# A change to a kernel

A Trainium2 kernel in raw Bass. Each change is traced through the code before it is run; then its result is given, and at the end why.

## The inputs

From the reference program:

~~~python
D_MODEL = 2048
BATCH = 1
SEQ = 256
DEPTH = 1
BRANCH_WIDTH = 1024
N_BRANCHES = 3
BLOCK_Q = 128
NORM_EPS = 1e-6
DA_HEADS = 8
DA_HEAD_DIM = 64
DA_V_DIM = 2 * DA_HEAD_DIM
ML_HEADS = 4
ML_QK_DIM = 128
ML_V_DIM = 256
ML_CONV = 4
ML_CHUNK = 64
ML_QK_WIDTH = 2 * ML_HEADS * ML_QK_DIM
DSA_HEADS = 8
DSA_LATENT = 256
DSA_V_DIM = 128
IDX_HEADS = 16
IDX_DIM = 64
IDX_TOPK_MAX = 256
IN_SPLITS = (
    DA_HEADS * 2 * DA_HEAD_DIM,
    DA_HEADS * 2 * DA_HEAD_DIM,
    DA_HEADS * DA_V_DIM,
    BRANCH_WIDTH,
    ML_QK_WIDTH,
    ML_HEADS * ML_V_DIM,
    2 * ML_HEADS,
    BRANCH_WIDTH,
    BRANCH_WIDTH,
    DSA_HEADS * DSA_LATENT,
    DSA_LATENT,
    IDX_HEADS * IDX_DIM,
    IDX_DIM,
    IDX_HEADS,
    BRANCH_WIDTH,
    N_BRANCHES * D_MODEL,
)
N_IN = sum(IN_SPLITS)
kernel_name = "hybrid_diffattn_mlstm_dsa_gated"
_drawn_inputs = setup_inputs
def setup_inputs(seed: int = 0) -> dict:
    key = jax.random.key(seed)
    ks = jax.random.split(key, 16)
    nrm = jax.random.normal
    f32 = jnp.float32
    x = nrm(ks[0], (BATCH, SEQ, D_MODEL), f32)
    pre_norm_g = 1.0 + 0.02 * nrm(ks[1], (DEPTH, D_MODEL), f32)
    w_in = nrm(ks[2], (DEPTH, D_MODEL, N_IN), f32) * (D_MODEL ** -0.5)
    da_lambda = 0.1 * nrm(ks[3], (DEPTH, 4, DA_HEAD_DIM), f32)
    da_norm_g = 1.0 + 0.02 * nrm(ks[4], (DEPTH, DA_V_DIM), f32)
    ml_conv_w = nrm(ks[5], (DEPTH, ML_CONV, ML_QK_WIDTH), f32) * (ML_CONV ** -0.5)
    ml_conv_b = 0.02 * nrm(ks[6], (DEPTH, ML_QK_WIDTH), f32)
    base = jnp.stack([jnp.zeros((ML_HEADS,), f32), jnp.linspace(3.0, 6.0, ML_HEADS, dtype=f32)])
    ml_gate_b = base[None] + 0.1 * nrm(ks[7], (DEPTH, 2, ML_HEADS), f32)
    ml_norm_g = 1.0 + 0.02 * nrm(ks[8], (DEPTH, ML_V_DIM), f32)
    dsa_kv_norm_g = 1.0 + 0.02 * nrm(ks[9], (DEPTH, DSA_LATENT), f32)
    dsa_ik_norm_g = 1.0 + 0.02 * nrm(ks[10], (DEPTH, IDX_DIM), f32)
    dsa_w_uv = nrm(ks[11], (DEPTH, DSA_HEADS, DSA_LATENT, DSA_V_DIM), f32) * (DSA_LATENT ** -0.5)
    w_branch = nrm(ks[12], (DEPTH, N_BRANCHES, BRANCH_WIDTH, D_MODEL), f32) * (BRANCH_WIDTH ** -0.5)
    w_out = nrm(ks[13], (DEPTH, D_MODEL, D_MODEL), f32) * (D_MODEL ** -0.5)
    post_norm_g = 1.0 + 0.02 * nrm(ks[14], (DEPTH, D_MODEL), f32)
    return {"x": x, "pre_norm_g": pre_norm_g, "w_in": w_in, "da_lambda": da_lambda,
            "da_norm_g": da_norm_g, "ml_conv_w": ml_conv_w, "ml_conv_b": ml_conv_b,
            "ml_gate_b": ml_gate_b, "ml_norm_g": ml_norm_g, "dsa_kv_norm_g": dsa_kv_norm_g,
            "dsa_ik_norm_g": dsa_ik_norm_g, "dsa_w_uv": dsa_w_uv, "w_branch": w_branch,
            "w_out": w_out, "post_norm_g": post_norm_g}
def setup_inputs(seed=0):
    import zlib
    import numpy as np
    out = dict(_drawn_inputs(seed))
    spreads = {}
    factors = {'da_lambda': 8.0,
     'da_norm_g': 4.81,
     'ml_conv_b': 8.0,
     'ml_norm_g': 7.666,
     'dsa_kv_norm_g': 8.0,
     'dsa_ik_norm_g': 3.815,
     'post_norm_g': 3.942}
    for name, (base, spread) in spreads.items():
        noise = np.random.default_rng([zlib.crc32(name.encode()), seed]).standard_normal(out[name].shape)
        drawn = base * np.exp(spread * noise) if base else spread * noise
        out[name] = __import__('jax').numpy.asarray(drawn.astype(out[name].dtype))
    for name, factor in factors.items():
        out[name] = (out[name] * factor).astype(out[name].dtype)
    return out
~~~

## The kernel

This version passes the check below. Parts that the changes do not touch are left out, as marked.

~~~python
import math
from contextlib import ExitStack
import concourse.bass as bass
from concourse import mybir
F32 = mybir.dt.float32
F32R = mybir.dt.float32r
ALU = mybir.AluOpType
ACT = mybir.ActivationFunctionType
AX = mybir.AxisListType
P = 128
D_MODEL = 2048
SEQ = 256
TILES = SEQ // P
KT = D_MODEL // P
WIDTH = 1024
YT = WIDTH // P
BRANCHES = 3
EPS = 1e-6
LAM_INIT = 0.8 - 0.6 * math.exp(0.0)
DA_HEADS, DA_DIM, DA_V = 8, 64, 128
ML_HEADS, ML_QK, ML_V, ML_CONV = 4, 128, 256, 4
DSA_HEADS, DSA_LATENT, DSA_V = 8, 256, 128
IDX_HEADS, IDX_DIM, TOPK = 16, 64, SEQ // 4
COL_A = 0
COL_ML_QKV = 4096
COL_ML_IF = 6144
COL_ML_OZ = 6152
COL_DSA_Q = 8200
COL_DSA_KV = 10248
COL_IQ = 10504
COL_IK = 11528
COL_DSA_Z = 11608
COL_GATES = 12632
KV0, IK0, IW0, IF0, SMALL = 0, 256, 320, 336, 344
X_LOADS = 8
X_COLS = D_MODEL // X_LOADS
GROUP = 512
UNIT_KT = 2
RING = 4
AHEAD = 4
FULL_UNITS = KT // UNIT_KT
HALF_UNITS = YT // UNIT_KT
IDX_TURNS = 2
IQ_TURN = 2
LATE = SEQ - TOPK
MASKED = -1e38
TAKEN = -3e38
class Part:
    def __init__(self, unit0, group0, turns, units, groups):
        self.unit0, self.group0, self.turns, self.units, self.groups = unit0, group0, turns, units, groups
    def unit(self, i, k):
        return i * self.units + (self.unit0 + k)
    def group(self, i, k):
        return i * self.groups + (self.group0 + k)
    def next(self, turns, units, groups):
        return Part(self.unit0 + self.turns * self.units, self.group0 + self.turns * self.groups,
                    turns, units, groups)
PA0 = Part(0, 0, 1, 2 * FULL_UNITS, 2)
PS = PA0.next(1, FULL_UNITS, 1)
PA1 = PS.next(1, 2 * FULL_UNITS, 2)
PA = PA1.next(2, 2 * FULL_UNITS, 2)
PB = PA.next(4, 2 * FULL_UNITS, 2)
PC = PB.next(4, 2 * FULL_UNITS, 2)
PAIR_UNITS = FULL_UNITS + HALF_UNITS
PP = [PC.next(4, PAIR_UNITS, 2)]
PV = PP[0].next(1, 2, 2)
PP.append(PV.next(4, PAIR_UNITS, 2))
PP.append(PP[1].next(4, PAIR_UNITS, 2))
PO = PP[2].next(1, 4 * FULL_UNITS, 4)
ALL_UNITS = PO.unit0 + PO.units
LAST_KEPT = RING
def landed_count(part, i, k):
    use = (part.unit0 + k) // RING
    small0, small1 = PS.unit0 // RING, PA1.unit0 // RING
    small_uses = min(max(use + 1 - small0, 0), small1 - small0)
    return i * (16 * part.units // RING) + (16 * (use + 1) + 32 * small_uses)
def unit_width(part, k):
    return SMALL if PS.unit0 <= part.unit0 + k < PA1.unit0 else GROUP
class Steps:
    def __init__(self, engine, sem):
        self.engine, self.sem, self.base, self.k, self.per, self.i = engine, sem, 0, 0, 0, 0
    def enter(self, i, per):
        self.base, self.i, self.per, self.k = self.base + self.k, i, per, 0
    def leave(self, turns):
        assert self.k == self.per, (self.k, self.per)
        self.base, self.k, self.per, self.i = self.base + turns * self.per, 0, 0, 0
    def step(self, instruction):
        self.k += 1
        instruction.then_inc(self.sem, 1)
        self.engine.wait_ge(self.sem, self.i * self.per + (self.base + self.k))
def build(nc, x, pre_norm_g, w_in, da_lambda, da_norm_g, ml_conv_w, ml_conv_b, ml_gate_b, ml_norm_g,
          dsa_kv_norm_g, dsa_ik_norm_g, dsa_w_uv, w_branch, w_out, post_norm_g, out):
    with ExitStack() as ctx:
        def sb(name, shape, dt=F32):
            return ctx.enter_context(nc.sbuf_tensor(name, shape, dt))
        def sem(name):
            return ctx.enter_context(nc.semaphore(name))
        xboth = sb("xboth", [P, KT, 2, SEQ], F32R)
        xhi, xlo = xboth[:, :, 0, :], xboth[:, :, 1, :]
        raw = sb("raw", [P, RING, UNIT_KT, GROUP])
        whi = sb("whi", [P, RING, UNIT_KT, GROUP], F32R)
        wlo = sb("wlo", [P, RING, UNIT_KT, GROUP], F32R)
# ... lines 103 to 147 left out
        def view(base, at, *shape):
            n = 1
            for s in shape:
                n *= s
            flat = base[:, at:at + n]
            if len(shape) == 2:
                return flat.rearrange("p (a b) -> p a b", a=shape[0])
            if len(shape) == 3:
                return flat.rearrange("p (a b c) -> p a b c", a=shape[0], b=shape[1])
            return flat
# ... lines 158 to 188 left out
        rows_d = nc.dram_tensor("gate_rows", (ML_HEADS, SEQ), F32, kind="Internal").ap()
# ... lines 190 to 203 left out
        dsa_pT = view(room1, 512, 3 * P)
        dsa_s = view(scratch, 1152, 3 * P)
        dsa_sig = view(scratch, 1536, TILES, P)
        yb_T = [view(room0, 0, 4, SEQ), view(scratch, 768, 4, SEQ)]
        yc_T = view(area0[:, 0, :], 2048, 4, SEQ)
        MERGED_AT = {7: (0,), 8: (1,), 9: (2, 3), 10: (4,), 11: (5,)}
        merged_T = [view(area0[:, c // 2, :], 1024 * (c % 2), 4, SEQ) for c in range(3)]
        out_sb = area0[:, :, 0:D_MODEL]
        x_again = area0[:, :, D_MODEL:2 * D_MODEL]
        post_g = area1[:, 0, D_MODEL:2 * D_MODEL]
        stream = [[ctx.enter_context(nc.psum_tensor(f"stream{g}{t}", [P, GROUP], F32)) for t in range(TILES)]
                  for g in range(2)]
        M = [ctx.enter_context(nc.psum_tensor(f"mixer{n}", [P, GROUP], F32)) for n in range(4)]
        x_banks = [M[1], M[2], stream[1][0], stream[1][1], M[0], M[1], M[2], M[3]]
        def x_bank(k):
            return M[3] if k == 1 else x_banks[k // 2]
        def out_pair(g):
            return (PP[2].group0 + g) % 2
        iq_group0 = PC.group0 + 2 * IQ_TURN
        iq_banks = [stream[(iq_group0 + j // 2) % 2][j % 2] for j in range(4)]
        x_landed = [sem(f"x_landed{n}") for n in range(X_LOADS)]
        rows_landed, g_landed = sem("rows_landed"), sem("g_landed")
        consts_landed = sem("consts_landed")
        half_landed = [sem(f"half_landed{n}") for n in range(2)]
        half_whi, half_wlo = sem("half_whi"), sem("half_wlo")
        raw_landed = [sem(f"raw_landed{n}") for n in range(RING)]
        uv_landed = sem("uv_landed")
        end_landed = sem("end_landed")
        stored = sem("stored")
        whi_ready = sem("whi_ready")
        wlo_ready = sem("wlo_ready")
        units_done = sem("units_done")
        banks_free = sem("banks_free")
        masks_ready = sem("masks_ready")
        dve_step, pool_step = sem("dve_step"), sem("pool_step")
        ssx_ready, msx_ready, stdx_ready = sem("ssx_ready"), sem("msx_ready"), sem("stdx_ready")
        cols_turned, cols_ready = sem("cols_turned"), sem("cols_ready")
        rstdx_ready, x_turned = sem("rstdx_ready"), sem("x_turned")
        xhi_ready, xlo_ready = sem("xhi_ready"), sem("xlo_ready")
        lam_sum_ready, lam_exp_ready = sem("lam_sum_ready"), sem("lam_exp_ready")
        kv_squared = sem("kv_squared")
# ... lines 245 to 278 left out
        ROW_OUT = D_MODEL // GROUP
# ... lines 280 to 286 left out
        def _(sp):
            def load_group(units, part, i, k0, source, col, ahead=False, waited=False):
                for u in range(units):
                    k = k0 + u
                    slot = (part.unit0 + k) % RING
                    if not (waited and u == 0):
                        sp.wait_ge(wlo_ready, part.unit(i, k) - RING + 1 + (ahead and u == units - 1))
                    sp.dma_start(raw[:, slot, :, :],
                                 source[:, UNIT_KT * u:UNIT_KT * (u + 1), bass.ds(col, GROUP)]
                                 ).then_inc(raw_landed[slot], 16)
            def load_small(u):
                slot = (PS.unit0 + u) % RING
                sp.wait_ge(wlo_ready, PS.unit(0, u) - RING + 1)
                for at, col, n in ((KV0, COL_DSA_KV, DSA_LATENT), (IK0, COL_IK, IDX_DIM + IDX_HEADS),
                                   (IF0, COL_ML_IF, 2 * ML_HEADS)):
                    sp.dma_start(raw[:, slot, :, at:at + n],
                                 w_in_d[:, UNIT_KT * u:UNIT_KT * (u + 1), col:col + n]
                                 ).then_inc(raw_landed[slot], 16)
            def load_x(n):
                part_of_x = slice(n * X_COLS, (n + 1) * X_COLS)
                sp.dma_start(x_sb[:, :, part_of_x], x_d[:, :, part_of_x]).then_inc(x_landed[n], 16)
            def load_first(u, halves=(slice(None),)):
                if u >= RING:
                    sp.wait_ge(wlo_ready, u - RING + 1)
                for j in halves:
                    sp.dma_start(raw[:, u % RING, j, :],
                                 w_in_d[:, UNIT_KT * u:UNIT_KT * (u + 1), COL_A:COL_A + GROUP][:, j, :]
                                 ).then_inc(half_landed[u] if j == 0 else raw_landed[u % RING], 16)
            load_x(0)
            load_first(0, (0,))
            load_x(1)
            load_first(0, (1,))
            load_first(1, (0, 1))
            for u in range(2, 4):
                load_x(u)
                load_first(u)
            for n in range(4, 6):
                load_x(n)
            for u in range(4, FULL_UNITS):
                load_first(u)
                if u < 6:
                    load_x(u + 2)
            sp.dma_start(rows[0:32, :], ml_conv_w[0].rearrange("j (b d) -> (j b) d", d=P)).then_inc(rows_landed, 16)
            sp.dma_start(rows[32:40, :], ml_conv_b[0].rearrange("(b d) -> b d", d=P)).then_inc(rows_landed, 16)
            load_group(FULL_UNITS, PA0, 0, FULL_UNITS, w_in_d, COL_A + GROUP)
            for to, of in ((lam_in[:, :, :].rearrange("p a b -> p (a b)"), da_lambda[0].rearrange("a b -> (a b)")),
                           (da_g[:, :], da_norm_g[0]), (ml_g[:, :], ml_norm_g[0]), (kv_g[:, :], dsa_kv_norm_g[0]),
                           (ik_g[:, :], dsa_ik_norm_g[0]), (gate_b[:, :], ml_gate_b[0].rearrange("a b -> (a b)"))):
                sp.dma_start(to, of.partition_broadcast(P)).then_inc(consts_landed, 16)
            for u in range(FULL_UNITS):
                load_small(u)
            for g in range(2):
                load_group(FULL_UNITS, PA1, 0, g * FULL_UNITS, w_in_d, COL_A + (2 + g) * GROUP)
            with sp.Fori(0, PA.turns) as i:
                for g in range(2):
                    load_group(FULL_UNITS, PA, i, g * FULL_UNITS, w_in_d, i * 2 * GROUP + (COL_A + (4 + g) * GROUP))
            for turn0, col in ((0, COL_ML_QKV), (2, COL_ML_OZ)):
# ... lines 344 to 358 left out
            for b in range(BRANCHES):
                if b == 1:
                    for g in range(2):
                        slot = (PV.unit0 + g) % RING
                        sp.wait_ge(wlo_ready, PV.unit0 + g - RING + 1)
                        for c in range(2):
                            if c == 1:
                                sp.wait_ge(uv_landed, 16 * (g + 1))
                            sp.dma_start(raw[:, slot, c, :].rearrange("p (h v) -> p h v", v=P),
                                         dsa_w_uv[0, 4 * g:4 * g + 4, c * P:(c + 1) * P].rearrange("h p v -> p h v")
                                         ).then_inc(raw_landed[slot] if c else uv_landed, 16)
                if b == BRANCHES - 1:
                    break
# ... lines 372 to 391 left out
        def _(pool):
# ... lines 393 to 408 left out
            def fetch_da(at, n):
                nc.gpsimd.tensor_copy((da_q, da_k, da_v)[n], area0[:, :, bass.ds(at + n * WIDTH, P)]
                                      ).then_inc(da_v_fetched if n == 2 else da_fetched, 1)
            def put_da(at):
                nc.gpsimd.tensor_tensor(da_sq, da_o, da_o, ALU.mult).then_inc(da_pool, 1)
                nc.gpsimd.tensor_copy(area0[:, :, bass.ds(at, P)], da_o).then_inc(da_pool, 1)
# ... lines 415 to 433 left out
            with pool.Fori(0, PC.turns) as i:
                pool.wait_ge(units_done, PC.unit(i, 0))
                for a in range(2):
                    nc.gpsimd.tensor_copy(ml_qk[:, a, :, :], area1[:, :, bass.ds(i * P + a * 512, P)]
# ... lines 438 to 457 left out
            def fetch_iw(at):
                nc.gpsimd.tensor_copy(iw_pair, small[:, :, bass.ds(at, 2)]).then_inc(iw_fetched, 1)
# ... lines 460 to 471 left out
        def _(act):
            def round_unit(part, i, k):
                n = k + AHEAD
                slot = (part.unit0 + n) % RING
                width = unit_width(part, n)
                act.wait_ge(raw_landed[slot], landed_count(part, i, n))
                if part.unit0 + n >= RING:
                    act.wait_ge(units_done, part.unit(i, n) - RING + 1)
                nc.scalar.activation(whi[:, slot, :, 0:width], raw[:, slot, :, 0:width], ACT.Copy
                                     ).then_inc(whi_ready, 1)
            def take_group(part, i, k_end, bank_pair, to, width=GROUP):
                act.wait_ge(units_done, part.unit(i, k_end))
                for t in range(TILES):
                    nc.scalar.activation(to[t], stream[bank_pair][t][:, 0:width], ACT.Copy, scale=rstdx[:, t:t + 1]
                                         ).then_inc(banks_free, 1)
            nc.scalar.dma_start(rows_g[:, :], pre_norm_g[0].rearrange("(b d) -> b d", d=P)).then_inc(g_landed, 16)
            act.wait_ge(cols_turned, 1)
            nc.scalar.activation(cols[:, 40:56], M[0][:, 0:KT], ACT.Copy).then_inc(cols_ready, 1)
            act.wait_ge(cols_ready, 1)
            def x_high(k):
                nc.scalar.activation(xhi[:, k, :], x_bank(k)[:, (k % 2) * SEQ:(k % 2 + 1) * SEQ], ACT.Copy,
                                     scale=cols[:, 40 + k:41 + k]).then_inc(xhi_ready, 1)
            def round_half(u, j):
                act.wait_ge(raw_landed[u] if j else half_landed[u], 16)
                nc.scalar.activation(whi[:, u, j, :], raw[:, u, j, :], ACT.Copy
                                     ).then_inc(whi_ready if j else half_whi, 1)
            for j in range(2):
                act.wait_ge(x_turned, j + 1)
                x_high(j)
                round_half(0, j)
            for b in range(1, 8):
                if b >= 4:
                    round_unit(PA0, 0, b - AHEAD)
                act.wait_ge(x_turned, b + 2)
                for k in range(2 * b, 2 * b + 2):
                    x_high(k)
                if b == 1:
                    for j in range(2):
                        round_half(1, j)
                elif b < 4:
                    round_unit(PA0, 0, b - AHEAD)
            def square_x(t):
                nc.scalar.activation(area1[:, t, 0:D_MODEL], x_sb[:, t, :], ACT.Square,
                                     accum_out=ssx[:, t:t + 1]).then_inc(ssx_ready, 1)
            def take_da(part, i, g, of_turn):
                take_group(part, i, (g + 1) * FULL_UNITS, (part.group0 + g) % 2,
                           [area0[:, t, bass.ds(i * 2 * GROUP + (of_turn * 2 + g) * GROUP, GROUP)]
                            for t in range(TILES)])
            for u in range(FULL_UNITS - AHEAD, FULL_UNITS):
                round_unit(PA0, 0, u)
                if u in (5, 6):
                    square_x(u - 5)
            act.wait_ge(msx_ready, 1)
            nc.scalar.activation(rstdx, rstdx, ACT.Sqrt).then_inc(stdx_ready, 1)
            act.wait_ge(rstdx_ready, 2)
            take_da(PA0, 0, 0, 0)
            for u in range(FULL_UNITS, 2 * FULL_UNITS):
                round_unit(PA0, 0, u)
            take_da(PA0, 0, 1, 0)
            for u in range(FULL_UNITS):
                round_unit(PS, 0, u)
            take_group(PS, 0, FULL_UNITS, PS.group0 % 2, [small[:, t, :] for t in range(TILES)], SMALL)
            for g in range(2):
                for u in range(FULL_UNITS):
                    round_unit(PA1, 0, g * FULL_UNITS + u)
                    if g == 0 and u == 1:
                        act.wait_ge(lam_sum_ready, 2)
                        nc.scalar.activation(lam2, lam2, ACT.Exp).then_inc(lam_exp_ready, 1)
                        act.wait_ge(row_ready, 1)
                        nc.scalar.activation(forget_t, forget_t, ACT.Exp).then_inc(row_act, 1)
                    if g == 0 and u == 2:
                        act.wait_ge(row_act, 1)
                        nc.scalar.activation(forget_t, forget_t, ACT.Ln, bias=one).then_inc(row_act, 1)
                    if g == 0 and u == 3:
                        act.wait_ge(kv_ms_ready, 1)
                        nc.scalar.activation(rstdkv[:, 0:4], rstdkv[:, 0:4], ACT.Sqrt).then_inc(kv_std_ready, 1)
                take_da(PA1, 0, g, 1)
            with act.Fori(0, PA.turns) as i:
                for g in range(2):
                    for u in range(FULL_UNITS):
                        round_unit(PA, i, g * FULL_UNITS + u)
                    take_da(PA, i, g, 2)
            act.wait_ge(conv_turned, 1)
            nc.scalar.activation(cols[:, 0:40], M[3][:, 0:40], ACT.Copy).then_inc(cols_ready, 1)
            act.wait_ge(row_ready, 2)
            nc.scalar.activation(row_c, row_c, ACT.Exp, scale=-1.0).then_inc(row_act, 1)
            nc.scalar.dma_start(rows_d, row_negM).then_inc(rows_stored, 16)
            with act.Fori(0, PB.turns) as i:
                for s in range(2):
                    h = i * 2 + s
                    for u in range(FULL_UNITS):
                        round_unit(PB, i, s * FULL_UNITS + u)
                        if u == 1:
                            nc.scalar.activation(da_sig, area0[:, :, bass.ds(h * P + 3 * WIDTH, P)], ACT.Tanh,
# ... lines 566 to 614 left out
            def gates(part, i, n0):
                act.wait_ge(units_done, part.unit(i, FULL_UNITS))
                act.wait_ge(prod_ready, i * 2 + (2 * n0 + 2))
                for t in range(TILES):
                    nc.scalar.activation(sig[:, t, :], stream[part.group0 % 2][t][:, :], ACT.Tanh,
                                         scale=half_rstdx[:, t:t + 1]).then_inc(gate_tanh, 1)
# ... lines 621 to 640 left out
            def round_y(b, turned):
                nc.scalar.activation(yhi[:, 2 * b:2 * b + 2, :], turned, ACT.Copy).then_inc(yhi_ready, 1)
# ... lines 643 to 645 left out
            for g in range(2):
                round_unit(PV, 0, g)
                act.wait_ge(units_done, PV.unit0 + g + 1)
                for t in range(TILES):
                    nc.scalar.activation(dsa_v[:, t, g * GROUP:(g + 1) * GROUP], stream[(PV.group0 + g) % 2][t][:, :],
# ... lines 651 to 670 left out
            def merged_high(b):
                if b < 6:
                    act.wait_ge(merged_turned, b // 2 + 1)
                    turned = merged_T[b // 2][:, 2 * (b % 2):2 * (b % 2) + 2, :]
                else:
                    act.wait_ge(merged_psum, b - 5)
                    turned = M[b % 4][:, :].rearrange("p (k s) -> p k s", k=2)
                nc.scalar.activation(xhi[:, 2 * b:2 * b + 2, :], turned, ACT.Copy).then_inc(merged_hi, 1)
            for i in range(PP[2].turns - 1):
                for v in range(PAIR_UNITS):
# ... lines 681 to 691 left out
            for v in range(PAIR_UNITS):
# ... lines 693 to 695 left out
                if v >= FULL_UNITS - 1:
                    act.wait_ge(units_done, PP[2].unit(PP[2].turns - 1, FULL_UNITS))
                    for b in MERGED_AT[v]:
                        merged_high(b)
            act.wait_ge(lam_sum_ready, 2)
            nc.scalar.activation(sqrt_first, one, ACT.Sqrt)
            for g in range(ROW_OUT):
                for u in range(FULL_UNITS):
                    if g == 0 and u == 2:
                        for b in range(6, 8):
                            merged_high(b)
                    if PO.unit0 + g * FULL_UNITS + u + AHEAD < ALL_UNITS:
                        round_unit(PO, 0, g * FULL_UNITS + u)
                for t in range(TILES):
                    if g == ROW_OUT - 1 and t == 0:
                        act.wait_ge(out_first_done, 1)
                    else:
                        act.wait_ge(units_done, PO.unit0 + (g + 1) * FULL_UNITS)
                    nc.scalar.activation(mixed[:, t, 0:GROUP], stream[out_pair(g)][t][:, :], ACT.Square,
                                         accum_out=sso[:, t, g:g + 1]).then_inc(out_ss, 1)
                    if g == ROW_OUT - 1:
# ... lines 717 to 721 left out
        def _(dve):
            steps = Steps(dve, dve_step)
            def turn_block(to, of, n):
                p, c = n // 4, n % 4
                return nc.vector.transpose(to[c * 32:(c + 1) * 32, :, :, p * 32:(p + 1) * 32],
                                           of[p * 32:(p + 1) * 32, :, :, c * 32:(c + 1) * 32])
            def split_unit(part, i, k):
                n = k + AHEAD
                slot = (part.unit0 + n) % RING
                width = unit_width(part, n)
                dve.wait_ge(whi_ready, part.unit(i, n) + 1)
                nc.vector.tensor_tensor(wlo[:, slot, :, 0:width], raw[:, slot, :, 0:width],
                                        whi[:, slot, :, 0:width].bitcast(F32), ALU.subtract).then_inc(wlo_ready, 1)
            steps.step(nc.vector.memset(tiny[:, 132:154], 0.0))
            nc.vector.memset(spare[0], 0.0).then_inc(banks_free, 4)
# ... lines 737 to 739 left out
            nc.vector.memset(spare[4], 0.0).then_inc(ylo_ready, 1)
            nc.vector.memset(spare[6], 0.0).then_inc(dsa_y, 1)
            nc.vector.memset(spare[7], 0.0).then_inc(gate_tanh, 2)
            nc.vector.memset(spare[8], 0.0).then_inc(prod_ready, 2)
            steps.step(nc.vector.memset(one, 1.0))
            dve.wait_ge(cols_ready, 1)
            def x_low(k):
                dve.wait_ge(xhi_ready, k + 1)
                nc.vector.scalar_tensor_tensor(xlo[:, k, :], x_bank(k)[:, (k % 2) * SEQ:(k % 2 + 1) * SEQ],
                                               cols[:, 40 + k:41 + k], xhi[:, k, :].bitcast(F32),
                                               ALU.mult, ALU.subtract).then_inc(xlo_ready, 1)
            def split_half(u, j):
                dve.wait_ge(whi_ready if j else half_whi, u + 1)
                nc.vector.tensor_tensor(wlo[:, u, j, :], raw[:, u, j, :], whi[:, u, j, :].bitcast(F32),
                                        ALU.subtract).then_inc(wlo_ready if j else half_wlo, 1)
            for j in range(2):
                x_low(j)
                split_half(0, j)
            for b in range(1, 8):
                if b >= 4:
                    split_unit(PA0, 0, b - AHEAD)
                dve.wait_ge(xhi_ready, 2 * b + 2)
                for k in range(2 * b, 2 * b + 2):
                    x_low(k)
                if b == 1:
                    for j in range(2):
                        split_half(1, j)
                elif b < 4:
                    split_unit(PA0, 0, b - AHEAD)
            for u in range(FULL_UNITS - AHEAD, FULL_UNITS):
                split_unit(PA0, 0, u)
            dve.wait_ge(ssx_ready, 2)
            nc.vector.tensor_scalar(rstdx, ssx, 1.0 / D_MODEL, EPS, ALU.mult, ALU.add).then_inc(msx_ready, 1)
            dve.wait_ge(stdx_ready, 1)
            nc.vector.reciprocal(rstdx, rstdx).then_inc(rstdx_ready, 1)
            dve.wait_ge(rstdx_ready, 1)
            nc.vector.tensor_scalar(half_rstdx, rstdx, 0.5, None, ALU.mult).then_inc(rstdx_ready, 1)
            for u in range(FULL_UNITS, 2 * FULL_UNITS):
                split_unit(PA0, 0, u)
            for u in range(FULL_UNITS):
                split_unit(PS, 0, u)
            for v in range(2 * FULL_UNITS):
                split_unit(PA1, 0, v)
                if v == 0:
                    dve.wait_ge(consts_landed, 6 * 16)
# ... lines 785 to 828 left out
            def turn_qk(h, blocks):
                dve.wait_ge(da_fetched, 2 * h + 2)
                for n in blocks:
                    last = turn_block(da_qkT.rearrange("p n (t s) -> p n t s", t=TILES), da_qk, n)
                if n == 15:
                    last.then_inc(da_turned, 1)
# ... lines 835 to 932 left out
            def take_iq(g):
                for j in range(4):
                    if j < 3:
                        dve.wait_ge(iq_block, 3 * g + j + 1)
                    else:
                        dve.wait_ge(units_done, PC.unit(IQ_TURN, (g + 1) * FULL_UNITS))
                    nc.vector.tensor_reduce(iqT[g][:, j, TOPK:], iq_banks[j][:, 0:2 * LATE].rearrange("p (a s) -> p s a", a=2),
                                            AX.X, ALU.add).then_inc(iq_taken, 1)
                nc.vector.memset(spare[0], 0.0).then_inc(banks_free, TILES)
# ... lines 942 to 1025 left out
            def gate_branch(part, i, n0):
                dve.wait_ge(units_done, part.unit(i, PAIR_UNITS))
                dve.wait_ge(gate_tanh, i * 2 + (2 * n0 + 4))
                for t in range(TILES):
# ... lines 1030 to 1038 left out
            def turn_yb(n):
                c = n // 16
                last = turn_block(yb_T[c].rearrange("p k (t s) -> p k t s", t=TILES),
                                  area1[:, :, 3 * WIDTH + c * 512:3 * WIDTH + (c + 1) * 512].rearrange(
                                      "p t (k d) -> p k t d", d=P), n % 16)
                if n % 16 == 15:
                    last.then_inc(y_turned, 2)
# ... lines 1046 to 1068 left out
            def turn_q(h, blocks):
                dve.wait_ge(dsa_fetched, h + 1)
                for n in blocks:
                    last = turn_block(dsa_qT.rearrange("p k (t s) -> p k t s", t=TILES),
                                      dsa_q.rearrange("p t (k d) -> p k t d", d=P), n)
                if n == 15:
                    last.then_inc(dsa_turned, 1)
            def carry_wait():
                nc.vector.tensor_copy(wait_carrier, causal[:, 0:1])
# ... lines 1078 to 1103 left out
            def split_y(b, turned, rounded):
                dve.wait_ge(yhi_ready, rounded)
                nc.vector.tensor_tensor(ylo[:, 2 * b:2 * b + 2, :], turned, yhi[:, 2 * b:2 * b + 2, :].bitcast(F32),
                                        ALU.subtract).then_inc(ylo_ready, 1)
# ... lines 1108 to 1115 left out
            def turn_yc(n):
                if n == 0:
                    dve.wait_ge(dsa_y, 1 + TILES * DSA_HEADS // 2)
                last = turn_block(yc_T.rearrange("p k (t s) -> p k t s", t=TILES),
                                  area0[:, :, 3 * WIDTH:3 * WIDTH + 512].rearrange("p t (k d) -> p k t d", d=P), n)
                if n == 15:
                    last.then_inc(y_turned, 2)
# ... lines 1123 to 1153 left out
            def turn_mixed(c, n):
                if n == 0:
                    dve.wait_ge(mixed_added, 2 * (PP[1].turns + c + 1))
                last = turn_block(merged_T[c].rearrange("p k (t s) -> p k t s", t=TILES),
                                  mixed[:, :, c * GROUP:(c + 1) * GROUP].rearrange("p t (k d) -> p k t d", d=P), n)
                if n == 15:
                    last.then_inc(merged_turned, 1)
            dve.wait_ge(mixed_added, 2 * PP[1].turns)
            for i in range(PP[2].turns - 1):
                for v in range(PAIR_UNITS):
# ... lines 1164 to 1167 left out
                    if i == 0 and v == 1:
                        for b in range(2, 4):
                            split_y(b, M[b][:, :].rearrange("p (k s) -> p k s", k=2), 8 + b - 1)
                    if i == 0 and v == 5:
                        for b in range(2):
                            split_y(b, yc_T[:, 2 * b:2 * b + 2, :], 10 + b + 1)
                    if i > 0 and v < 8:
                        for n in range(2):
                            turn_mixed(i - 1, 2 * v + n)
                gate_branch(PP[2], i, 8)
            def merged_low(b):
                dve.wait_ge(merged_hi, b + 1)
                turned = (merged_T[b // 2][:, 2 * (b % 2):2 * (b % 2) + 2, :] if b < 6
                          else M[b % 4][:, :].rearrange("p (k s) -> p k s", k=2))
                nc.vector.tensor_tensor(xlo[:, 2 * b:2 * b + 2, :], turned,
                                        xhi[:, 2 * b:2 * b + 2, :].bitcast(F32), ALU.subtract).then_inc(merged_lo, 1)
            for v in range(PAIR_UNITS):
                split_unit(PP[2], PP[2].turns - 1, v)
                if v < 8:
                    for n in range(2):
# ... lines 1188 to 1192 left out
            def take_out(g, t):
                columns = slice(g * GROUP, (g + 1) * GROUP)
                dve.wait_ge(out_ss, TILES * g + t + 1)
                nc.vector.tensor_tensor(out_sb[:, t, columns], stream[out_pair(g)][t][:, :], post_g[:, columns],
                                        ALU.mult).then_inc(out_taken, 1)
            dve.wait_ge(end_landed, 48)
            for g in range(ROW_OUT):
                for u in range(FULL_UNITS):
                    if g == 0 and u == 2:
                        for b in range(6, 8):
                            merged_low(b)
                    if PO.unit0 + g * FULL_UNITS + u + AHEAD < ALL_UNITS:
                        split_unit(PO, 0, g * FULL_UNITS + u)
                if g < ROW_OUT - 1:
                    for t in range(TILES):
# ... lines 1208 to 1213 left out
            for t in range(TILES):
                take_out(ROW_OUT - 1, t)
                dve.wait_ge(out_std, t + 1)
                nc.vector.reciprocal(rstdo[:, t:t + 1], rstdo[:, t:t + 1]).then_inc(rstdo_ready, 1)
                dve.wait_ge(rstdo_ready, t + 1)
                dve.wait_ge(out_taken, TILES * (ROW_OUT - 1) + t + 1)
                for g in range(ROW_OUT):
                    to = out_sb[:, t, g * GROUP:(g + 1) * GROUP]
                    nc.vector.scalar_tensor_tensor(to, to, rstdo[:, t:t + 1],
                                                   x_again[:, t, g * GROUP:(g + 1) * GROUP],
                                                   ALU.mult, ALU.add).then_inc(y_dve, 1)
        @block.tensor
        def _(pe):
            def multiply(part, i, k, u, units, bank_pair, left_hi, left_lo, width=GROUP, tiles=range(TILES)):
                slot = (part.unit0 + k) % RING
                halves = part is PA0 and k < 2
                if not halves:
                    pe.wait_ge(wlo_ready, part.unit(i, k) + 1)
                for j in range(UNIT_KT):
                    if halves:
                        pe.wait_ge(xlo_ready, UNIT_KT * k + j + 1)
                        pe.wait_ge(wlo_ready if j else half_wlo, k + 1)
                    kt = UNIT_KT * u + j
                    first, final = kt == 0, kt == UNIT_KT * units - 1
                    for t in tiles:
                        to = stream[bank_pair][t][:, 0:width]
                        tokens = slice(t * P, (t + 1) * P)
                        high, low = whi[:, slot, j, 0:width], wlo[:, slot, j, 0:width]
                        nc.tensor.matmul(to, left_hi[:, kt, tokens], high, start=first, stop=False)
                        nc.tensor.matmul(to, left_hi[:, kt, tokens], low, start=False, stop=False)
                        last = nc.tensor.matmul(to, left_lo[:, kt, tokens], high, start=False, stop=final)
                if tiles[-1] == TILES - 1:
                    last.then_inc(units_done, 1)
                elif final:
                    last.then_inc(out_first_done, 1)
            def open_banks(part, i, k):
                pe.wait_ge(banks_free, i * (2 * part.groups) + (2 * (part.group0 + k) + 2))
            pe.wait_ge(masks_ready, 1)
            def keep_busy(n):
                for _ in range(n):
                    nc.tensor.transpose(stream[0][1][:, 0:P], ident[:, :], ident[:, :])
            keep_busy(4)
            pe.wait_ge(g_landed, 16)
            nc.tensor.transpose(M[0][:, 0:KT], rows_g[:, :], ident[0:KT, 0:KT]).then_inc(cols_turned, 1)
            keep_busy(5)
            def turn_x(b):
                pe.wait_ge(x_landed[b], 16)
                if b == 4:
                    pe.wait_ge(cols_ready, 1)
                if b >= 5:
                    pe.wait_ge(xlo_ready, 2 * (b - 5) + 2)
                for j in range(2):
                    for t in range(TILES):
                        kt = 2 * b + j
                        last = nc.tensor.transpose(x_bank(kt)[:, j * SEQ + t * P:j * SEQ + (t + 1) * P],
                                                   x_sb[:, t, kt * P:(kt + 1) * P], ident[:, :])
                    if b == 0 or j == 1:
                        last.then_inc(x_turned, 1)
            turn_x(0)
            keep_busy(6)
            turn_x(1)
            for u in range(FULL_UNITS):
                pe.wait_ge(xlo_ready, UNIT_KT * u + (1 if u == 0 else 2))
                multiply(PA0, 0, u, u, FULL_UNITS, 0, xhi, xlo)
                if u + 2 < FULL_UNITS:
                    turn_x(u + 2)
            open_banks(PA0, 0, 1)
            for u in range(FULL_UNITS):
                multiply(PA0, 0, FULL_UNITS + u, u, FULL_UNITS, 1, xhi, xlo)
            open_banks(PS, 0, 0)
            for u in range(FULL_UNITS):
                multiply(PS, 0, u, u, FULL_UNITS, PS.group0 % 2, xhi, xlo, SMALL)
            for g in range(2):
                open_banks(PA1, 0, g)
                for u in range(FULL_UNITS):
                    multiply(PA1, 0, g * FULL_UNITS + u, u, FULL_UNITS, (PA1.group0 + g) % 2, xhi, xlo)
            with pe.Fori(0, PA.turns) as i:
                for g in range(2):
                    open_banks(PA, i, g)
                    for u in range(FULL_UNITS):
                        multiply(PA, i, g * FULL_UNITS + u, u, FULL_UNITS, (PA.group0 + g) % 2, xhi, xlo)
            pe.wait_ge(rows_landed, 2 * 16)
            nc.tensor.transpose(M[3][:, 0:40], rows[:, :], ident[0:40, 0:40]).then_inc(conv_turned, 1)
            with pe.Fori(0, PB.turns) as i:
                for s in range(2):
                    h = i * 2 + s
                    open_banks(PB, i, s)
                    for u in range(FULL_UNITS):
                        multiply(PB, i, s * FULL_UNITS + u, u, FULL_UNITS, (PB.group0 + s) % 2, xhi, xlo)
                        if u == 2:
                            pe.wait_ge(da_turned, h + 1)
# ... lines 1305 to 1327 left out
            def project_iq(v, blocks):
                g, u = v // FULL_UNITS, v % FULL_UNITS
                slot = (PC.unit0 + v) % RING
                pe.wait_ge(wlo_ready, PC.unit(IQ_TURN, v) + 1)
                for j in blocks:
                    if u == 0:
# ... lines 1334 to 1350 left out
                if 3 in blocks:
                    last.then_inc(units_done, 1)
            def project_iq_pair(v):
                for blocks in ((0, 1), (2, 3)):
                    for n in (v, v + 1):
                        project_iq(n, blocks)
# ... lines 1357 to 1403 left out
            def gate_units(part, i, v, n0):
                if v == 0:
                    pe.wait_ge(gate_tanh, i * 2 + (2 * n0 + 2))
                multiply(part, i, v, v, FULL_UNITS, part.group0 % 2, xhi, xlo)
            def branch_units(part, i, v, n0, ylo_count):
                if v == FULL_UNITS:
                    pe.wait_ge(prod_ready, i * 2 + (2 * n0 + 2))
                    pe.wait_ge(banks_free, 4 + 2 * PP[0].group0)
                    pe.wait_ge(ylo_ready, ylo_count)
                multiply(part, i, v, v - FULL_UNITS, HALF_UNITS, (part.group0 + 1) % 2, yhi, ylo)
# ... lines 1414 to 1478 left out
            def turn_merged(b):
                for j in range(2):
                    for t in range(TILES):
                        kt = 2 * b + j
                        last = nc.tensor.transpose(M[b % 4][:, j * SEQ + t * P:j * SEQ + (t + 1) * P],
                                                   mixed[:, t, kt * P:(kt + 1) * P], ident[:, :])
                last.then_inc(merged_psum, 1)
# ... lines 1486 to 1530 left out
_INS = ["x", "pre_norm_g", "w_in", "da_lambda", "da_norm_g", "ml_conv_w", "ml_conv_b", "ml_gate_b", "ml_norm_g",
        "dsa_kv_norm_g", "dsa_ik_norm_g", "dsa_w_uv", "w_branch", "w_out", "post_norm_g"]
def kernel(**inputs):
# ... lines 1534 to 1538 left out
    for name in _INS:
        a = np.ascontiguousarray(inputs[name])
        arrays[f"in_{name}"] = a
        args.append(nc.dram_tensor(f"in_{name}", a.shape, mybir.dt.from_np(a.dtype), kind="ExternalInput").ap())
    out = nc.dram_tensor("out_0", (1, SEQ, D_MODEL), F32, kind="ExternalOutput").ap()
# ... lines 1544 to 1547 left out
~~~

## The check

Each version is built for the chip and then run in the instruction-level simulator with its race detector on. The run must end, and the outputs must be finite and agree with the reference within bounds. A version can fail by a data race, a semaphore race, a deadlock, NaN or inf, wrong values, a read of memory that it has not written, or a refusal by the build. The simulator fills memory that was never written with NaN and refuses most reads of bytes that still belong to an earlier tile.

## Change 1, to the kernel above

~~~diff
--- before.py
+++ after.py
@@ -32,7 +32,8 @@
 COL_DSA_Z = 11608
 COL_GATES = 12632
 KV0, IK0, IW0, IF0, SMALL = 0, 256, 320, 336, 344
-X_LOADS = 8
+X_LOADS = 4
+EARLY = 3
 X_COLS = D_MODEL // X_LOADS
 GROUP = 512
 UNIT_KT = 2
@@ -216,7 +217,7 @@
         M = [ctx.enter_context(nc.psum_tensor(f"mixer{n}", [P, GROUP], F32)) for n in range(4)]
         x_banks = [M[1], M[2], stream[1][0], stream[1][1], M[0], M[1], M[2], M[3]]
         def x_bank(k):
-            return M[3] if k == 1 else x_banks[k // 2]
+            return {1: M[3], 3: M[0]}.get(k, x_banks[k // 2])
         def out_pair(g):
             return (PP[2].group0 + g) % 2
         iq_group0 = PC.group0 + 2 * IQ_TURN
@@ -224,7 +225,7 @@
         x_landed = [sem(f"x_landed{n}") for n in range(X_LOADS)]
         rows_landed, g_landed = sem("rows_landed"), sem("g_landed")
         consts_landed = sem("consts_landed")
-        half_landed = [sem(f"half_landed{n}") for n in range(2)]
+        half_landed = [sem(f"half_landed{n}") for n in range(EARLY)]
         half_whi, half_wlo = sem("half_whi"), sem("half_wlo")
         raw_landed = [sem(f"raw_landed{n}") for n in range(RING)]
         uv_landed = sem("uv_landed")
@@ -313,19 +314,16 @@
                                  w_in_d[:, UNIT_KT * u:UNIT_KT * (u + 1), COL_A:COL_A + GROUP][:, j, :]
                                  ).then_inc(half_landed[u] if j == 0 else raw_landed[u % RING], 16)
             load_x(0)
-            load_first(0, (0,))
+            load_first(0, (0, 1))
+            load_first(1, (0, 1))
             load_x(1)
-            load_first(0, (1,))
-            load_first(1, (0, 1))
-            for u in range(2, 4):
-                load_x(u)
+            load_first(2, (0, 1))
+            load_first(3)
+            for n in range(2, X_LOADS):
+                load_x(n)
+                load_first(n + 2)
+            for u in range(6, FULL_UNITS):
                 load_first(u)
-            for n in range(4, 6):
-                load_x(n)
-            for u in range(4, FULL_UNITS):
-                load_first(u)
-                if u < 6:
-                    load_x(u + 2)
             sp.dma_start(rows[0:32, :], ml_conv_w[0].rearrange("j (b d) -> (j b) d", d=P)).then_inc(rows_landed, 16)
             sp.dma_start(rows[32:40, :], ml_conv_b[0].rearrange("(b d) -> b d", d=P)).then_inc(rows_landed, 16)
             load_group(FULL_UNITS, PA0, 0, FULL_UNITS, w_in_d, COL_A + GROUP)
@@ -495,21 +493,22 @@
                 act.wait_ge(raw_landed[u] if j else half_landed[u], 16)
                 nc.scalar.activation(whi[:, u, j, :], raw[:, u, j, :], ACT.Copy
                                      ).then_inc(whi_ready if j else half_whi, 1)
-            for j in range(2):
-                act.wait_ge(x_turned, j + 1)
-                x_high(j)
-                round_half(0, j)
-            for b in range(1, 8):
-                if b >= 4:
-                    round_unit(PA0, 0, b - AHEAD)
-                act.wait_ge(x_turned, b + 2)
+            for u in range(EARLY):
+                if u == 0:
+                    round_half(0, 0)
+                for j in range(UNIT_KT):
+                    act.wait_ge(x_turned, UNIT_KT * u + j + 1 if u < 2 else 5)
+                    x_high(UNIT_KT * u + j)
+                    if u == 1:
+                        round_half(1, j)
+                if u != 1:
+                    for j in range(u == 0, UNIT_KT):
+                        round_half(u, j)
+            for b in range(EARLY, FULL_UNITS):
+                act.wait_ge(x_turned, b + 3)
                 for k in range(2 * b, 2 * b + 2):
                     x_high(k)
-                if b == 1:
-                    for j in range(2):
-                        round_half(1, j)
-                elif b < 4:
-                    round_unit(PA0, 0, b - AHEAD)
+                round_unit(PA0, 0, b - AHEAD)
             def square_x(t):
                 nc.scalar.activation(area1[:, t, 0:D_MODEL], x_sb[:, t, :], ACT.Square,
                                      accum_out=ssx[:, t:t + 1]).then_inc(ssx_ready, 1)
@@ -752,20 +751,23 @@
                 dve.wait_ge(whi_ready if j else half_whi, u + 1)
                 nc.vector.tensor_tensor(wlo[:, u, j, :], raw[:, u, j, :], whi[:, u, j, :].bitcast(F32),
                                         ALU.subtract).then_inc(wlo_ready if j else half_wlo, 1)
-            for j in range(2):
-                x_low(j)
-                split_half(0, j)
-            for b in range(1, 8):
-                if b >= 4:
-                    split_unit(PA0, 0, b - AHEAD)
+            for u in range(EARLY):
+                if u == 0:
+                    split_half(0, 0)
+                for j in range(UNIT_KT):
+                    if u > 0:
+                        dve.wait_ge(xhi_ready, UNIT_KT * u + (j + 1 if u == 1 else 2))
+                    x_low(UNIT_KT * u + j)
+                    if u == 1:
+                        split_half(1, j)
+                if u != 1:
+                    for j in range(u == 0, UNIT_KT):
+                        split_half(u, j)
+            for b in range(EARLY, FULL_UNITS):
                 dve.wait_ge(xhi_ready, 2 * b + 2)
                 for k in range(2 * b, 2 * b + 2):
                     x_low(k)
-                if b == 1:
-                    for j in range(2):
-                        split_half(1, j)
-                elif b < 4:
-                    split_unit(PA0, 0, b - AHEAD)
+                split_unit(PA0, 0, b - AHEAD)
             for u in range(FULL_UNITS - AHEAD, FULL_UNITS):
                 split_unit(PA0, 0, u)
             dve.wait_ge(ssx_ready, 2)
@@ -1226,13 +1228,8 @@
         def _(pe):
             def multiply(part, i, k, u, units, bank_pair, left_hi, left_lo, width=GROUP, tiles=range(TILES)):
                 slot = (part.unit0 + k) % RING
-                halves = part is PA0 and k < 2
-                if not halves:
-                    pe.wait_ge(wlo_ready, part.unit(i, k) + 1)
+                pe.wait_ge(wlo_ready, part.unit(i, k) + 1)
                 for j in range(UNIT_KT):
-                    if halves:
-                        pe.wait_ge(xlo_ready, UNIT_KT * k + j + 1)
-                        pe.wait_ge(wlo_ready if j else half_wlo, k + 1)
                     kt = UNIT_KT * u + j
                     first, final = kt == 0, kt == UNIT_KT * units - 1
                     for t in tiles:
@@ -1246,34 +1243,65 @@
                     last.then_inc(units_done, 1)
                 elif final:
                     last.then_inc(out_first_done, 1)
+            def multiply_early(u, j):
+                kt = UNIT_KT * u + j
+                high, low = whi[:, u, j, :], wlo[:, u, j, :]
+                def times(left, right):
+                    for t in range(TILES):
+                        last = nc.tensor.matmul(stream[0][t][:, :], left[:, kt, t * P:(t + 1) * P], right,
+                                                start=kt == 0 and left is xhi and right is high, stop=False)
+                    return last
+                pe.wait_ge(xhi_ready, kt + 1)
+                pe.wait_ge(whi_ready if j else half_whi, u + 1)
+                times(xhi, high)
+                if kt == 0:
+                    pe.wait_ge(half_wlo, 1)
+                    times(xhi, low)
+                    pe.wait_ge(xlo_ready, 1)
+                    last = times(xlo, high)
+                else:
+                    pe.wait_ge(xlo_ready, kt + 1)
+                    times(xlo, high)
+                    pe.wait_ge(wlo_ready if j else half_wlo, u + 1)
+                    last = times(xhi, low)
+                if j == UNIT_KT - 1:
+                    last.then_inc(units_done, 1)
             def open_banks(part, i, k):
                 pe.wait_ge(banks_free, i * (2 * part.groups) + (2 * (part.group0 + k) + 2))
             pe.wait_ge(masks_ready, 1)
             def keep_busy(n):
                 for _ in range(n):
                     nc.tensor.transpose(stream[0][1][:, 0:P], ident[:, :], ident[:, :])
-            keep_busy(4)
+            keep_busy(9)
             pe.wait_ge(g_landed, 16)
             nc.tensor.transpose(M[0][:, 0:KT], rows_g[:, :], ident[0:KT, 0:KT]).then_inc(cols_turned, 1)
-            keep_busy(5)
+            keep_busy(2)
             def turn_x(b):
-                pe.wait_ge(x_landed[b], 16)
+                pe.wait_ge(x_landed[b // 2], 16)
                 if b == 4:
-                    pe.wait_ge(cols_ready, 1)
+                    pe.wait_ge(xlo_ready, 4)
                 if b >= 5:
                     pe.wait_ge(xlo_ready, 2 * (b - 5) + 2)
                 for j in range(2):
+                    if b == 1 and j == 1:
+                        pe.wait_ge(cols_ready, 1)
                     for t in range(TILES):
                         kt = 2 * b + j
                         last = nc.tensor.transpose(x_bank(kt)[:, j * SEQ + t * P:j * SEQ + (t + 1) * P],
                                                    x_sb[:, t, kt * P:(kt + 1) * P], ident[:, :])
-                    if b == 0 or j == 1:
+                    if b < 2 or j == 1:
                         last.then_inc(x_turned, 1)
             turn_x(0)
-            keep_busy(6)
             turn_x(1)
-            for u in range(FULL_UNITS):
-                pe.wait_ge(xlo_ready, UNIT_KT * u + (1 if u == 0 else 2))
+            for u in range(EARLY):
+                for j in range(UNIT_KT):
+                    multiply_early(u, j)
+                    if u == 0 and j == 1:
+                        turn_x(2)
+                    if u > 0 and j == 1:
+                        turn_x(u + 2)
+            for u in range(EARLY, FULL_UNITS):
+                pe.wait_ge(xlo_ready, UNIT_KT * u + 2)
                 multiply(PA0, 0, u, u, FULL_UNITS, 0, xhi, xlo)
                 if u + 2 < FULL_UNITS:
                     turn_x(u + 2)
~~~

### Trace

1. The hunks in order.
- Constants: `X_LOADS` 8 to 4 makes `X_COLS` 512; `EARLY = 3` is new.
- `x_bank`: k=3 moves to `M[0]`.
- `half_landed` grows to 3 semaphores.
- SP: load order changes, and unit 2 is loaded as halves.
- ACT and DVE: first-group loops are rewritten (`xhi_ready`, `whi_ready`, `half_whi`, `xlo_ready`, `wlo_ready`, `half_wlo`).
- PE: `multiply` loses its `halves` waits; `multiply_early` is new; `keep_busy` counts change; `turn_x` has new waits and one more `x_turned` increment; the driving loop changes.

2. x loads. `load_x(n)` brings columns 512n to 512n+511, which are kt 4n to 4n+3. `turn_x(b)` reads kt 2b and 2b+1 after `x_landed[b // 2]`: b=0,1 use index 0, b=3 uses index 1 (kt 6,7), b=7 uses index 3 (kt 14,15). Each semaphore receives one 16. Coverage is exact.

3. SP order is now x0, f0 halves, f1 halves, x1, f2 halves, f3, x2, f4, x3, f5, f6, f7. Is every unit loaded once? The loop over n=2,3 gives f4 and f5, and the tail gives f6 and f7, so yes. In `load_first(2, (0, 1))`, j=0 increments `half_landed[2]` and j=1 `raw_landed[2]`; `load_first(3)` passes a slice, not equal to 0, so it increments `raw_landed[3]`. After the second round slot 2 holds 32, the value `landed_count` gives for n=6. f4 waits for `wlo_ready` 1, f7 for 4. Can x3, queued behind f4, block that? `wlo_ready` 1 needs only x0, f0 and the gate columns, so no cycle.

4. Raw reuse. The half split of slot u increments `half_wlo` for j=0, then `wlo_ready` for j=1, both on DVE, whose queue is strict FIFO. f6 waits for `wlo_ready` 3, following both half splits of unit 2. ACT's read of half 1 precedes through `whi_ready`, of half 0 through `half_whi`. Neither half is overwritten while being read. The second increment of `raw_landed[2]` also follows ACT's wait for its first 16.

5. `x_turned` counts. `if b < 2 or j == 1` gives 1,2 for b=0, 3,4 for b=1, 5 for b=2, 6 to 10 for b=3 to 7. ACT waits for 1,2, then 3,4 (`UNIT_KT * u + j + 1`), then 5 for u=2, and `b + 3` = 6 to 10. All match. `square_x` comes after 10, so all of `x_sb` has landed.

6. Banks. k=0 is M[1], k=1 M[3], k=2 M[2], k=3 M[0] at columns 256 to 511; k=4,5 share `stream[1][0]`, k=6,7 `stream[1][1]`, then M[0], M[1], M[2], M[3] in pairs. M[0] also carries the turned gate in columns 0:16. Does the k=3 transpose collide with ACT's copy of them? The Trainium skill's PSUM page forbids two engines on one bank and quadrant at once even at disjoint columns. `if b == 1 and j == 1: pe.wait_ge(cols_ready, 1)` stands before that write, and the increment is on the copy itself. No collision.

7. Bank reuse. `turn_x(4)` overwrites M[0] after `xlo_ready` 4, so `x_low(3)` is done, and it waited for `x_high(3)`. `turn_x(5)` overwrites M[1] after 2 (k=0 done). `turn_x(6)` overwrites M[2] after 4 (k=2 done). `turn_x(7)` overwrites M[3] after 6 (k=1 done). All four are covered.

8. ACT against DVE reads. For k=0..3 each bank holds one block, so `x_low(k)` after `xhi_ready` k+1 finds ACT in another bank. For u=2, k=4,5 share a bank: DVE waits for `UNIT_KT * u + 2` = 6 before `x_low(4)`, after both ACT reads. For b=3 the wait is 8, for b=7 it is 16. PE signals shared pairs only after j=1. Reads never overlap in one bank.

9. Loop indices on ACT and DVE. `range(u == 0, UNIT_KT)` gives j=1 for u=0 and j=0,1 for u=2; u=1 is interleaved. Halves in order are (0,0),(0,1),(1,0),(1,1),(2,0),(2,1). Then b=3..7 calls `round_unit` with k=-1..3, so n=3..7; the following loop gives n=8..11. No unit is skipped or doubled. For n=3, `landed_count` is 16 and no `units_done` wait applies; n=4 waits for 1; n=7 for 4.

10. `multiply_early(0,0)`: waits `xhi_ready` 1 and `half_whi` 1, multiplies hi by hi with start true on each `stream[0][t]`. Does `left is xhi and right is high` hold in the right call only? The same Python objects are passed; the other calls pass `low` or `xlo`, so start is false. `half_wlo` 1 precedes xhi by low, `xlo_ready` 1 precedes xlo by high. The two tiles are separate banks, and the earlier `keep_busy` writes are overwritten by the first matmul, which has start true.

11. Others: kt=1 waits xhi 2, `whi_ready` 1, xlo 2, `wlo_ready` 1. kt=4 waits xhi 5, `half_whi` 3, xlo 5, `half_wlo` 3. kt=5 waits xhi 6, `whi_ready` 3, xlo 6, `wlo_ready` 3. Each operand has its writer's count. The three products per kt are all present. `units_done` rises to 1, 2, 3, and follows every read of its slot because matmuls complete in program order. So n=4 may overwrite `whi` slot 0 after 1; `wlo` slot 0 follows via `whi_ready` 5.

12. The removed `halves` branch served k=0,1 of PA0 only, which no longer pass through `multiply`. From u=3 the waits are xlo 8 and `wlo_ready` 4; u=7 gives 16 and 8, and its final matmul stops the group.

13. Is there a cycle? PE runs turns 0,1, multiply 0, turn 2, multiply 1, turn 3, multiply 2, turn 4, multiply 3, turn 5, multiply 4, turn 6, multiply 5, turn 7. ACT at u=2 needs turn 2, which follows multiply 0, which needs only u=0 work. Multiply 3 needs b=3 work, which needs turn 3. ACT at b=5 needs turn 5, after multiply 3. At b=7 it needs turn 7, after multiply 5, which needs only b=5 work (xlo 12, `wlo_ready` 6). ACT's first `round_half(0, 0)` needs only f0, and DVE's first split needs only that. `turn_x(1)` waits for `cols_ready`, produced before ACT's loops. Progress is assured.

14. `stream[1]` is opened for group 1 after PE passed xlo 16, so its x blocks have been read. Other users of `x_landed` or `x_turned` could lie only in omitted lines; none is printed. The partly omitted functions are not touched.

15. Weighing: every changed count and bank closes. The riskiest new access is the k=3 transpose into M[0] beside the gate columns, closed by the `cols_ready` wait on entry and by `xlo_ready` 4 for its reuse. The forecast is that the version passes, the remaining doubt being in omitted lines.

Verdict before the run: it passes the check (chance of passing: 93 in 100).

### Result

The version passed the check. It also gave the right result on a Trainium2 chip.

## Why change 1 passed

A near version failed with a data race:

~~~text
PsumBankConflict: PSUM bank conflict (core 0): Activation READ(mixer2) and the earlier PE WRITE(mixer2) both use PSUM bank 6, partitions 0-31, and nothing orders them: the earlier instruction is PE instruction #20 and engine Activation is only synchronized with PE instructions through #18.
Prior Instruction I-5114 :  PE Matmult out=[dt.float32@mixer2_set+384:[[512, 128], [1, 128]]] in=[dt.float32@ident_set:[[128, 128], [1, 128]], dt.float32@mixed_set+2432:[[4096, 128], [1, 128]]] start_tensor_calc=True stop_tensor_calc=True is_transpose=True tile_size=(128, 128) tile_position=(0, 0)  update:S[x_turned]++1
[cut]
~~~

From that version to this one:

~~~diff
--- before.py
+++ after.py
@@ -218,5 +218,5 @@
         x_banks = [M[1], M[2], stream[1][0], stream[1][1], M[0], M[1], M[2], M[3]]
         def x_bank(k):
-            return M[3] if k == 1 else x_banks[k // 2]
+            return {1: M[3], 3: M[0]}.get(k, x_banks[k // 2])
         def out_pair(g):
             return (PP[2].group0 + g) % 2
@@ -498,5 +498,5 @@
                     round_half(0, 0)
                 for j in range(UNIT_KT):
-                    act.wait_ge(x_turned, UNIT_KT * u + j + 1)
+                    act.wait_ge(x_turned, UNIT_KT * u + j + 1 if u < 2 else 5)
                     x_high(UNIT_KT * u + j)
                     if u == 1:
@@ -506,5 +506,5 @@
                         round_half(u, j)
             for b in range(EARLY, FULL_UNITS):
-                act.wait_ge(x_turned, UNIT_KT * EARLY + (b - EARLY) + 1)
+                act.wait_ge(x_turned, b + 3)
                 for k in range(2 * b, 2 * b + 2):
                     x_high(k)
@@ -1280,13 +1280,15 @@
                 pe.wait_ge(x_landed[b // 2], 16)
                 if b == 4:
-                    pe.wait_ge(cols_ready, 1)
+                    pe.wait_ge(xlo_ready, 4)
                 if b >= 5:
                     pe.wait_ge(xlo_ready, 2 * (b - 5) + 2)
                 for j in range(2):
+                    if b == 1 and j == 1:
+                        pe.wait_ge(cols_ready, 1)
                     for t in range(TILES):
                         kt = 2 * b + j
                         last = nc.tensor.transpose(x_bank(kt)[:, j * SEQ + t * P:j * SEQ + (t + 1) * P],
                                                    x_sb[:, t, kt * P:(kt + 1) * P], ident[:, :])
-                    if b < EARLY or j == 1:
+                    if b < 2 or j == 1:
                         last.then_inc(x_turned, 1)
             turn_x(0)
~~~

The easiest place to break is a PSUM bank that PE fills in two parts while Activation already reads the first. In the near version `x_bank` put k=2 and k=3 both in `M[2]`. PE raised `x_turned` to 3 after k=2, and `x_high(2)` could then read mixer2 while PE still wrote k=3. The message shows this pair: the write at `mixer2_set+384` reads `mixed_set+2432`, likely k=3, t=1. It is PE #20, and Activation is synchronized only through #18. The rule, one bank and one set of partitions with no order, comes from the message, and the skill's PSUM page agrees.

Here `{1: M[3], 3: M[0]}` gives each of k=0 to 3 its own bank, so single-block signals are safe. From k=4 on pairs share a bank, so `if b < 2 or j == 1` signals b=2 once, and Activation waits for 5 before either block. The near version signalled b=2 twice, leaving the same exposure on `stream[1][0]` (by the code; the message does not show it).

`M[0]` also holds the turned `pre_norm_g`. `if b == 1 and j == 1: pe.wait_ge(cols_ready, 1)` keeps PE out until Activation has copied it. `pe.wait_ge(xlo_ready, 4)` keeps `turn_x(4)` off `M[0]` until `x_low(3)` has finished. The later waits `b + 3` give 6 to 10, matching the new increments.

The trace in hindsight. The forecast was right. Steps 5, 6, 7 and 8 decided it: the `x_turned` counts, the copy of the turned `pre_norm_g` out of `M[0]`, bank reuse and the one-block banks, which together cover the near version's fault. One claim is false. Step 13 says the first `round_half(0, 0)` "needs only f0" and that DVE's first split "needs only that". In queue order Activation first passes `act.wait_ge(cols_turned, 1)` and `act.wait_ge(cols_ready, 1)`, and DVE passes `dve.wait_ge(cols_ready, 1)`, so both also need the load of `pre_norm_g` and PE's transpose of it. Steps 3, 6 and 15 also misname that operand: `rows_g` is loaded from `pre_norm_g`, the norm gain, and is not a gate; the waits they count are right. No cycle follows, since that transpose precedes `turn_x(0)`. The pass settles step 14's doubt about other users of `x_landed` and `x_turned` in left-out lines for the simulator, and the chip gave the right result too.

To carry over. When a change signals a reader after each block instead of each pair, check that the next block goes to another PSUM bank, and that any bank newly borrowed for it is free of its earlier reader.
